# A change to a kernel

A Trainium2 kernel in raw Bass. Each change is traced through the code before it is run; then its result is given, and at the end why.

## The inputs

From the reference program:

~~~python
D_MODEL = 1024
BATCH = 1
SEQ = 2048
DEPTH = 1
DEC_BATCH = 8
DEC_SEQ = 8
PAST_LEN = 8192
PAGE_SIZE = 128
N_HEADS = 8
N_KV_HEADS = 2
HEAD_DIM = 64
GQA_GROUP = N_HEADS // N_KV_HEADS
N_IDX_HEADS = 8
D_IDX = 64
TOPK_MAX = 256
HGRN_HEADS = 4
HGRN_DK = 128
HGRN_DV = 128
HGRN_CHUNK = 64
NUM_BUCKETS = 32
MAX_EXACT = 16
MAX_DISTANCE = 128
ATTN_WIDTH = N_HEADS * HEAD_DIM
HGRN_WIDTH = HGRN_HEADS * HGRN_DV
MIX_WIDTH = ATTN_WIDTH + HGRN_WIDTH
D_FF = 4 * D_MODEL
QUERY_BLOCK = 128
EPS = 1e-6
kernel_name = "hymba_dsa_hgrn2_sandwich_step"
_drawn_inputs = setup_inputs
def setup_inputs(seed: int = 0) -> dict:
    key = jax.random.key(seed)
    ks = jax.random.split(key, 24)
    n_pages = PAST_LEN // PAGE_SIZE
    used = DEC_BATCH * n_pages
    n_phys = used + max(1, used // 4)
    proj = sum(_split_sizes())
    def nrm(k, shape, scale=1.0):
        return jax.random.normal(k, shape, dtype=jnp.float32) * scale
    def gain(k, shape):
        return 1.0 + nrm(k, shape, 0.02)
    page_table = jax.random.permutation(ks[0], n_phys)[:used].reshape(DEC_BATCH, n_pages).astype(jnp.int32)
    return {
        "x_prompt": nrm(ks[1], (BATCH, SEQ, D_MODEL)),
        "x_sample": nrm(ks[2], (DEC_BATCH, DEC_SEQ, D_MODEL)),
        "cache_k": nrm(ks[3], (DEPTH, n_phys, PAGE_SIZE, N_KV_HEADS, HEAD_DIM)),
        "cache_v": nrm(ks[4], (DEPTH, n_phys, PAGE_SIZE, N_KV_HEADS, HEAD_DIM)),
        "cache_idx_k": nrm(ks[5], (DEPTH, n_phys, PAGE_SIZE, D_IDX)),
        "state_hgrn": nrm(ks[6], (DEPTH, DEC_BATCH, HGRN_HEADS, HGRN_DK, HGRN_DV), 0.5),
        "page_table": page_table,
        "rel_bias": nrm(ks[7], (NUM_BUCKETS, N_HEADS), 0.5),
        "hgrn_lb_logits": nrm(ks[8], (DEPTH + 1, HGRN_HEADS * HGRN_DK)),
        "norm_pre_mix": gain(ks[9], (DEPTH, D_MODEL)),
        "norm_post_mix": gain(ks[10], (DEPTH, D_MODEL)),
        "norm_pre_mlp": gain(ks[11], (DEPTH, D_MODEL)),
        "norm_post_mlp": gain(ks[12], (DEPTH, D_MODEL)),
        "w_in": nrm(ks[13], (DEPTH, D_MODEL, proj), D_MODEL ** -0.5),
        "w_out": nrm(ks[14], (DEPTH, MIX_WIDTH, D_MODEL), MIX_WIDTH ** -0.5),
        "hgrn_out_norm": gain(ks[15], (DEPTH, HGRN_WIDTH)),
        "w_up": nrm(ks[16], (DEPTH, D_MODEL, D_FF), D_MODEL ** -0.5),
        "w_down": nrm(ks[17], (DEPTH, D_FF, D_MODEL), D_FF ** -0.5),
    }
def setup_inputs(seed=0):
    import zlib
    import numpy as np
    out = dict(_drawn_inputs(seed))
    spreads = {}
    factors = {'norm_post_mix': 10.737,
     'norm_pre_mlp': 37.81,
     'norm_post_mlp': 61.421,
     'hgrn_out_norm': 10.901,
     'rel_bias': 3.639,
     'cache_k': 3.232}
    for name, (base, spread) in spreads.items():
        noise = np.random.default_rng([zlib.crc32(name.encode()), seed]).standard_normal(out[name].shape)
        drawn = base * np.exp(spread * noise) if base else spread * noise
        out[name] = __import__('jax').numpy.asarray(drawn.astype(out[name].dtype))
    for name, factor in factors.items():
        out[name] = (out[name] * factor).astype(out[name].dtype)
    return out
~~~

## The kernel

This version passes the check below. Parts that the changes do not touch are left out, as marked.

~~~python
import math
from contextlib import ExitStack
import numpy as np
import concourse.bass as bass
from concourse import mybir
F32 = mybir.dt.float32
F32R = mybir.dt.float32r
BF16 = mybir.dt.bfloat16
I32 = mybir.dt.int32
ALU = mybir.AluOpType
ACT = mybir.ActivationFunctionType
AX = mybir.AxisListType
D = 1024
T = 2048
NS, TS = 8, 8
TA = T + NS * TS
P = 128
KD = D // P
HEADS, KVH, DH = 8, 2, 64
GROUP = HEADS // KVH
IH, DI = 8, 64
RH, DK = 4, 128
FF = 4 * D
PAST, PAGE = 8192, 128
# ... lines 25 to 27 left out
BUCKETS, MAX_EXACT, MAX_DIST = 32, 16, 128
C_Q, C_K, C_V, C_QI, C_KI, C_WI, C_RQ, C_RF, C_RI, C_RG, PROJ = np.cumsum(
# ... lines 30 to 33 left out
SKEW = 3 * P
LEVELS = 7
LEAST_K = 1e-37
ST = 512
NST = T // ST
class Chain:
    def __init__(self, eng, sem, base=0):
        self.eng, self.sem, self.base, self.n = eng, sem, base, 0
# ... lines 42 to 45 left out
def memory(nc, ctx):
    def sb(name, shape, dt=F32):
        return ctx.enter_context(nc.sbuf_tensor(name, shape, dt))
    def ps(name, shape, dt=F32):
        return ctx.enter_context(nc.psum_tensor(name, shape, dt))
    def sem(name):
        return nc.alloc_semaphore(name)
    return sb, ps, sem
# ... lines 54 to 56 left out
def projections(nc, io, sc, head):
    RAW = 3
# ... lines 59 to 67 left out
    with ExitStack() as ctx:
        sb, ps, sem = memory(nc, ctx)
# ... lines 70 to 73 left out
        ident = sb("identA", [P, P])
# ... lines 75 to 102 left out
        h_rdy, turned, h_hi, h_lo = sem("a_h"), sem("a_hTps"), sem("a_hThi"), sem("a_hTlo")
        sq_s, rs_s, rs_s_in, hs_rdy, turned_s, hs_hi, hs_lo = (sem(f"a_s_{n}") for n in ("sq", "rs", "rsin", "h", "ps", "hi", "lo"))
# ... lines 105 to 129 left out
        def wait_unit(eng, i, kind, n):
            if n < 3:
                eng.wait_ge(u_done, 3 * (NK * i + KINDS.index(kind)) + n + 1)
            else:
                eng.wait_ge(w_used, unit(i, kind, 3) + 1)
        def wait_sample(eng, kind):
            eng.wait_ge(s_done, KINDS.index(kind) + 1)
        def flat(a):
            return a.rearrange("p c t -> p (c t)")
        with nc.Block() as block:
            @block.sync
            def _(sp):
                cols = io["w_in"][0].rearrange("(k p) c -> p k c", p=P)
                def load(g):
# ... lines 144 to 155 left out
                    else:
                        c0 = {"rq": C_RQ, "rf": C_RF, "qi": C_QI, "ri": C_RI, "rg": C_RG}[kind]
                        sp.dma_start(raw[:, b, :].rearrange("p (k c) -> p k c", k=2), cols[:, own, c0:c0 + ST]).then_inc(w_in[b], 16)
# ... lines 159 to 226 left out
                sp.dma_start(ident[:, :], io["ident"]).then_inc(ident_in, 16)
# ... lines 228 to 258 left out
            def _(pool):
                pool.dma_start(xs[:, :], io["x_sample"].rearrange("b t (o d) -> (b t) o d", o=1)[:, 0, :]).then_inc(xs_in, 16)
                for i in range(1, NST):
                    pool.wait_ge(turned, KD * i)
# ... lines 263 to 284 left out
            def _(act):
# ... lines 286 to 306 left out
                def turned_high(i, k, b):
                    act.wait_ge(turned, KD * i + k + 1)
# ... lines 309 to 336 left out
                def sample(p):
                    def turned_rows(kind):
                        act.wait_ge(sT_ps, KINDS.index(kind) + 1)
# ... lines 340 to 344 left out
                    if p == 9:
                        act.wait_ge(sT_ps, KINDS.index("rg") + 1)
# ... lines 347 to 427 left out
            def _(dve):
# ... lines 429 to 459 left out
                def leave(i, kind, n):
                    wait_unit(dve, i, kind, n)
                    z = acc[:, bank(i, kind, n), :]
                    if kind == "kv":
# ... lines 464 to 466 left out
                        dve.sem_inc(kv_rdy, 1)
# ... lines 468 to 503 left out
                def sample(p):
                    if p == 4:
                        dve.wait_ge(sT_ps, 1)
                        keys_values(kvst_s, acc[0:SR, bank_s("kv"), :])
                        dve.sem_inc(kv_s_rdy, 1)
# ... lines 509 to 547 left out
                dve.sem_inc(lb_exp, 1)
# ... lines 549 to 601 left out
            def _(pe):
# ... lines 603 to 608 left out
                def turn(i, k, b):
                    for t in range(4):
                        mm = pe.transpose(acc[:, b, t * P:(t + 1) * P], xt[:, t, k * P:(k + 1) * P], ident[:, :])
                    mm.then_inc(turned, 1)
# ... lines 613 to 643 left out
                for t in range(4):
                    pe.wait_ge(h_rdy, t + 1)
                    for k in range(KD):
                        mm = pe.transpose(acc[:, k, t * P:(t + 1) * P], xt[:, t, k * P:(k + 1) * P], ident[:, :])
                        if t == 3:
                            mm.then_inc(turned, 1)
                for i in range(NST):
                    h = aT[:, i % 2, :, :, :]
                    for p in range(PER):
# ... lines 653 to 684 left out
                        if p in (5, 6):
                            c0 = 0 if p == 5 else 256
# ... lines 687 to 699 left out
                        if i == END - 1 and p == 18:
                            pe.wait_ge(hs_rdy, 1)
                            for k in range(KD):
                                pe.transpose(acc[:, 7, k * SR:(k + 1) * SR], xs[:, k * P:(k + 1) * P], ident[0:SR, 0:SR]).then_inc(turned_s, 1)
# ... lines 704 to 715 left out
def recurrence_prompt(nc, io, sc, gidx, gkv, ahead, head):
# ... lines 717 to 721 left out
    with ExitStack() as ctx:
        sb, ps, sem = memory(nc, ctx)
        qt, kt, bt, bk, vt, gt = (head[n] for n in ("r_q", "r_k", "r_b", "b_less_log_k", "r_v", "r_g"))
        ident, joined, second = (head[n] for n in ("identR", "level_mask_joined", "level_masks_second"))
# ... lines 726 to 734 left out
        S = sb("state", [P, RH, P])
# ... lines 736 to 738 left out
        lv = ps("levels", [P, 4, RH * P])
        pT, pO, pS = ps("kd_T", [P, RH * P]), ps("o", [P, 2, RH * P]), ps("s_new", [P, RH * P])
# ... lines 741 to 772 left out
        with nc.Block() as block:
            @block.sync
            def _(sp):
                def turned(dst, src, g, par, done):
                    sp.dma_start(dst[:, par, :, :], sc[src][:, :, bass.ds(g * P, P)].rearrange("h p t -> p h t")).then_inc(done[par], 16)
                def load_k(g, par):
                    turned(kt, "rkT", g, par, k_in)
                def load_b(g, par):
                    turned(bk, "rbkT", g, par, b_in)
                    turned(bt, "rbT", g, par, b_in)
                def load_qv(g, par):
                    turned(qt, "rqT", g, par, qv_in)
# ... lines 785 to 789 left out
                def store(g, par):
                    sp.wait_ge(mix_rdy, RH * g + RH)
                    sp.sem_inc(spare, 1)
                    sp.dma_start(sc["mix"][bass.ds(g * P, P), 512:1024],
                                 mx[:, par, :, :].rearrange("p h v -> p (h v)")).then_inc(mix_out[par], 16)
                for par in range(2):
                    sp.sem_inc(k_in[par], 16)
                    sp.sem_inc(b_in[par], 32)
                    sp.sem_inc(qv_in[par], 32)
                    sp.sem_inc(gate_rdy[par], 16)
                def index_inputs(r2):
                    if r2 == 0:
                        for dst, n in (("identX", "ident"), ("same_query", "same_query"), ("unseen", "unseen_new")):
# ... lines 803 to 805 left out
                    wsrc = sc["wi"][T:TA, :].rearrange("(j q) h -> h q j", q=TS)
                    for h in range(IH):
# ... lines 808 to 812 left out
                def next_inputs(g, par, before=None):
                    sp.wait_ge(lv_done, SLOTS * g + 1)
                    sp.sem_inc(spare, 1)
                    load_k(g + 2, par)
                    sp.wait_ge(exp_done, LEVELS * g + LEVELS)
                    sp.sem_inc(spare, 1)
# ... lines 819 to 823 left out
                    sp.sem_inc(spare, 1)
# ... lines 825 to 843 left out
            def _(pool):
                def body(g, j, par):
                    pool.wait_ge(b_in[par], 32 * j + 32)
                    pool.sem_inc(spare, 1)
                    for n in range(1, LEVELS):
# ... lines 849 to 854 left out
                        _, bs, ref = halves(flat(bt[:, par, :, :]), l)
# ... lines 856 to 870 left out
            def _(act):
# ... lines 872 to 887 left out
                def body(g, j, par):
                    first = isinstance(g, int) and g == 0
                    def decayed(h):
                        return act.activation(kd[:, h, :], bk[:, par, h, :], ACT.Exp, bias=bt[:, par, h, P - 1:P], scale=-1.0)
# ... lines 892 to 894 left out
                    act.activation(eb[:, par, :, :], bt[:, par, :, :], ACT.Exp).then_inc(eb_done, 1)
# ... lines 896 to 899 left out
                    for h in range(RH):
                        act.activation(X[:, ORDER[0], h * P:h * P + H], bk[:, par, h, 0:H], ACT.Exp, bias=bt[:, par, h, H - 1:H], scale=-1.0)
                        i = act.activation(X[:, ORDER[0], h * P + H:(h + 1) * P], bt[:, par, h, H:P], ACT.Exp, bias=mid[:, par, h:h + 1])
# ... lines 903 to 926 left out
            def _(dve):
# ... lines 928 to 930 left out
                dve.sem_inc(mix_out[1], 16)
# ... lines 932 to 941 left out
                def root_one(g):
                    dve.wait_ge(rs_done, 3 * g + 3)
                    dve.sem_inc(spare, 1)
                    dve.tensor_tensor(st[:, 2, :], st[:, 2, :], st[:, 1, :], ALU.mult).then_inc(vy_rdy, 1)
                def root_two(g):
                    dve.wait_ge(vy_rdy, g + 1)
                    dve.sem_inc(spare, 1)
                    dve.scalar_tensor_tensor(st[:, 3, :], st[:, 2, :], -3.0, st[:, 3, :], ALU.add, ALU.mult).then_inc(root_rdy, 1)
                def mix(g, j, par):
# ... lines 951 to 953 left out
                    dve.sem_inc(spare, 1)
# ... lines 955 to 957 left out
                def middle(g, j, par):
                    dve.wait_ge(b_in[par], 32 * j + 32)
                    dve.tensor_scalar(mid[:, par, :], bt[:, par, :, P // 2 - 1], -1.0, None, ALU.mult).then_inc(mid_rdy, 1)
                def body(g, j, par):
                    first = isinstance(g, int) and g == 0
                    q = qt[:, par, :, :]
                    def pick(slot):
                        dve.wait_ge(lv_done, SLOTS * g + slot + 1)
                        dve.wait_ge(cp_done, SLOTS * g + slot)
                        dve.sem_inc(spare, 1)
# ... lines 968 to 1020 left out
            def _(pe):
                def body(g, j, par):
# ... lines 1023 to 1040 left out
                    for slot in range(1, SLOTS):
# ... lines 1042 to 1047 left out
                        if slot == 3:
                            pe.wait_ge(kd_rdy, g + 1)
                            pe.wait_ge(kdn_rdy, g)
                            for h in range(RH):
                                kdt = pe.transpose(pT[:, h * P:(h + 1) * P], kd[:, h, :], ident[:, :])
# ... lines 1053 to 1068 left out
NT = T // P
FIRST = TOPK // P
SEARCHED = list(range(FIRST, NT))
NSRCH = len(SEARCHED)
# ... lines 1073 to 1075 left out
def split_search():
    cost, mine = {"dve": 4400.0, "act": 5500.0}, {"dve": [], "act": []}
    for i in sorted(SEARCHED, key=lambda i: -WIDTH[i]):
# ... lines 1079 to 1081 left out
        mine[who].append(i)
# ... lines 1083 to 1090 left out
HEAD_BYTES = 4 * sum(math.prod(shape[1:]) for _, shape, _ in HEAD_TILES)
def attention(nc, io, sc, head):
    with ExitStack() as ctx:
        sb, _, _ = memory(nc, ctx)
# ... lines 1095 to 1098 left out
        with ExitStack() as place:
            at = memory(nc, place)[0]
            at("ahead_skip", [P, SOFF[NT] + NEWC + 2 * T + 4 * IH * P + NT * IH + 3 * P + 64])
# ... lines 1102 to 1105 left out
        with ExitStack() as place:
# ... lines 1107 to 1109 left out
            entry = {"near": probs[:, 1, 1, :].rearrange("p (h w) -> p h w", h=HEADS),
                     "q": probs[:, 1, 2, 0:HEADS * P].rearrange("p (h t) -> p h t", h=HEADS),
                     "k": probs[:, 1, 2, HEADS * P:].rearrange("p (n t) -> p n t", n=KVH),
                     "v": probs[:, 1, 3, :].rearrange("p (i n d) -> p i n d", i=NT, n=KVH),
                     "ident": at("identP", [P, P])[:, :], "fold": at("foldP", [P, DH])[:, :]}
        own_semaphores(nc, recurrence_prompt, io, sc, gidx, gkv, ahead, head)
        with ExitStack() as pctx:
            score = memory(nc, pctx)[0]("score", [P, SOFF[NT]])
            with ExitStack() as sctx:
                sb = memory(nc, sctx)[0]
                score_s = sb("scoreS", [P, NEWC])
                first = {n: sb(n, shape, dt) for n, shape, dt in (
                    ("kiT", [P, T], F32), ("ki_high", [P, T], F32R), ("qi_rows", [P, 2, IH, P], F32), ("qi_parts", [P, 2, IH, P], F32R),
                    ("wi", [P, NT, IH], F32), ("later", [P, P], I32), ("bits", [P, 32], I32), ("bits_negated", [P, 32], I32),
                    ("fold", [P, P], F32), ("fold_twice", [P, P], F32))}
                own_semaphores(nc, index_sample, io, sc, score_s, gidx, first, ahead)
                own_semaphores(nc, score_prompt_and_search_sample, io, sc, score, score_s, keep, first)
                own_semaphores(nc, mark_sample, io, score_s, bad_s, keep)
            own_semaphores(nc, attend_sample_and_search_prompt, io, sc, bad_s, gkv, score, keep)
            own_semaphores(nc, mark_prompt_and_recur_sample, io, sc, score, keep, entry)
        own_semaphores(nc, attend_prompt, io, sc, probs, entry)
def load_index_queries(eng, sc, qr, n, done):
    i, b = SEARCHED[n], n % 2
    for half in range(2):
        src = sc["qiT"][:, 64 * half:64 * half + 64, i * P:(i + 1) * P].rearrange("b p t -> p b t")
        for r in range(0, P, 64):
            eng.dma_start(qr[r:r + 64, b, half:IH:2, :], src).then_inc(done, 16)
# ... lines 1137 to 1152 stand in the diff
        q_hi, q_lo = sem("i_q_hi"), sem("i_q_lo")
        rb, rb31 = sb("rel_bias", [BUCKETS, HEADS]), sb("rel_bias_far", [BUCKETS, HEADS])
        rbw = sb("rel_bias_wide", [BUCKETS, HEADS, P])
        boh = sb("bucket_of", [BUCKETS, SKEW])
        skew = sb("minus_bias", [P, HEADS, SKEW])
        b_const, b_wide, bt_ps, bt_rdy, sk_out = (sem("i_b_" + n) for n in ("const", "wide", "ps", "rdy", "out"))
        head_at = {24 + 14 * h: h for h in range(HEADS)}
        F_s, flip_s = keep["F_s"], keep["flip_s"]
        jd_s, ja_s = sb("junk_dve_s", [P, ND_S], BF16), sb("junk_act_s", [P, NA_S], BF16)
        fold, fold2, biti, bitn = (first[n] for n in ("fold", "fold_twice", "bits", "bits_negated"))
        cd, ca, sel_s = (sb(n, [P, 1]) for n in ("count_dve_s", "count_act_s", "keeps_s"))
        cand_s, ncand_s, kept_s = (sb(n, [P, 1], I32) for n in ("candidate_s", "minus_candidate_s", "kept_s"))
        cf_s, ncf_s = cand_s[:, :].bitcast(F32), ncand_s[:, :].bitcast(F32)
        cand_rdy, as_cnt, ds_cnt, folded, chain_s = (sem("i_s_" + n) for n in ("cand", "act", "dve", "folded", "chain"))
        ROUNDS, FOLD, UPDATE = 32, 5, 3
        units_wide = np.cumsum([0] + [w + 250 for i, c, w, h in UNITS])
        count_at = {r: int(np.searchsorted(units_wide, units_wide[-1] * r // ROUNDS, "right")) - 1 for r in range(ROUNDS)}
        for r in range(1, ROUNDS):
            count_at[r] = max(count_at[r], count_at[r - 1] + UPDATE + 1)
        assert count_at[ROUNDS - 1] < len(UNITS)
# ... lines 1173 to 1181 stand in the diff
                for n in range(2, NSRCH):
                    if n >= 4:
                        sp.wait_ge(q_lo, n - 3)
                    load_index_queries(sp, sc, qr, n, q_rdy[n % 2])
                sp.wait_ge(bt_rdy, HEADS)
                sp.dma_start(sc["skew"].rearrange("h p w -> p h w"), skew[:, :, :]).then_inc(sk_out, 16)
# ... lines 1188 to 1193 stand in the diff
                    pool.wait_ge(dots_done, tile_end[n - 2])
                    if n > 2:
                        pool.wait_ge(q_lo, n - 2)
                    pool.tensor_copy(qs[:, b, :, :], qr[:, b, :, :]).then_inc(q_hi, 1)
# ... lines 1198 to 1203 stand in the diff
                def fold_counts(r):
                    pe.wait_ge(as_cnt, r + 1)
# ... lines 1206 to 1211 stand in the diff
                        pe.wait_ge(q_lo, SEARCHED.index(i) - 1)
                    if u >= DB:
                        pe.wait_ge(relu_done, u - DB + 1)
                    if u - FOLD in round_of:
                        fold_counts(round_of[u - FOLD])
                    for c in range(0, wide, ST):
                        w = min(ST, wide - c)
                        k = slice(c0 + c, c0 + c + w)
# ... lines 1220 to 1225 stand in the diff
                        pe.matmul(bt, rbw[:, head_at[u], :], boh[:, :], start=True, stop=True).then_inc(bt_ps, 1)
                for r in LATE_FOLD:
                    fold_counts(r)
            @block.scalar
            def _(act):
                def count(r):
                    act.wait_ge(cand_rdy, r + 1)
                    act.wait_ge(as_cnt, r)
                    act.activation(ja_s[:, :], score_s[:, ND_S:NEWC], ACT.Sign, bias=ncf_s[:, 0:1], accum_out=ca[:, 0:1])\
                        .then_inc(as_cnt, 1)
                for u, (i, c0, wide, h) in enumerate(UNITS):
# ... lines 1237 to 1242 stand in the diff
            @block.vector
            def _(dve):
                link = Chain(dve, chain_s)
                def count(r):
                    dve.wait_ge(ds_cnt, r)
                    dve.tensor_scalar(jd_s[:, :], score_s[:, 0:ND_S], cf_s[:, 0:1], None, ALU.is_ge, ALU.add,
                                      accum_out=cd[:, 0:1]).then_inc(ds_cnt, 1)
                def update(r):
                    dve.wait_ge(folded, r + 1)
                    if r == 0:
                        link(dve.tensor_scalar(sel_s[:, :], pc, LEAST_S, None, ALU.is_ge))
                        link(dve.tensor_scalar(F_s[:, :], sel_s[:, :], -1.0, None, ALU.add))
                        link(dve.tensor_scalar(flip_s[:, :], sel_s[:, :], 2.0, -1.0, ALU.mult, ALU.add))
                    else:
                        link(dve.tensor_scalar(kept_s[:, :], pc, LEAST_S, None, ALU.is_ge))
# ... lines 1258 to 1260 left out
                    dve.sem_inc(cand_rdy, 1)
                link(dve.memset(cand_s[:, :], 0))
                link(dve.memset(ncand_s[:, :], 0))
                dve.sem_inc(cand_rdy, 1)
                dve.memset(sent[:, :], SENT).then_inc(z_rdy, 1)
                dve.wait_ge(z_rdy, 1)
                for u, (i, c0, wide, h) in enumerate(UNITS):
                    if u == min(head_at) - 8:
                        dve.wait_ge(b_const, 48)
                        dve.tensor_tensor(rb[:, :], rb31[:, :], rb[:, :], ALU.subtract).then_inc(b_wide, 1)
                        dve.wait_ge(b_wide, 1)
                        dve.tensor_copy(rbw[:, :, :], rb[:, :].rearrange("b (h o) -> b h o", o=1).to_broadcast([BUCKETS, HEADS, P]))\
                            .then_inc(b_wide, 1)
# ... lines 1274 to 1285 stand in the diff
                    if u in round_of:
                        count(round_of[u])
                    if u - 1 in head_at:
                        dve.wait_ge(bt_ps, head_at[u - 1] + 1)
                        dve.tensor_copy(skew[:, head_at[u - 1], :], bt).then_inc(bt_rdy, 1)
                for r in LATE_UPDATE:
                    update(r)
                dve.wait_ge(z_rdy, 1 + NSRCH)
def mark_prompt_and_recur_sample(nc, io, sc, score, keep, entry):
    LV = 3
    DT, AT_ = split_search()
    nd, columns = search_columns(DT, AT_)
    ACTS = slice(nd, nd + len(AT_))
    col = {i: n for n, i in enumerate(columns)}
    with ExitStack() as ctx:
        sb, ps, sem = memory(nc, ctx)
        F, flip = keep["F"], keep["flip"]
        Ff = F[:, :].bitcast(F32)
        jd = sb("junk_above", [P, T], BF16)
# ... lines 1305 to 1318 left out
        ident, lmask, ind = sb("identS", [P, P]), sb("level_masksS", [P, LEVELS + 1, P], I32), sb("seq_of", [NQ, NS])
# ... lines 1320 to 1324 left out
        lv, pK, pO, pR = ps("s_lv", [P, LV + 1, ST]), ps("s_pK", [NQ, ST]), ps("s_pO", [P, ST]), ps("s_pR", [NQ, ST])
# ... lines 1326 to 1332 left out
        TILES = SEARCHED[1:] + SEARCHED[:1]
        with nc.Block() as block:
            @block.sync
            def _(sp):
# ... lines 1337 to 1341 left out
                sp.dma_start(ident[:, :], io["ident"]).then_inc(ld, 16)
# ... lines 1343 to 1350 left out
                sp.dma_start(entry["near"], bass.AP(sc["skew"].tensor, P - 1, [[SKEW - 1, P], [P * SKEW, HEADS], [1, 2 * P]])).then_inc(entry_in, 16)
                sp.dma_start(entry["v"].rearrange("p i n d -> p i (n d)"), io["v_prompt"].rearrange("(i p) d -> p i d", p=P)).then_inc(entry_in, 16)
                sp.dma_start(entry["ident"], io["ident"]).then_inc(entry_in, 16)
# ... lines 1354 to 1356 left out
                for n, i in enumerate(TILES):
# ... lines 1358 to 1375 left out
            def _(act):
                def recurrence():
# ... lines 1378 to 1396 left out
                    act.sem_inc(a_st, 1)
# ... lines 1398 to 1414 left out
                for n, i in enumerate(TILES):
# ... lines 1416 to 1427 left out
            def _(dve):
# ... lines 1429 to 1435 left out
                def recurrence():
# ... lines 1437 to 1482 left out
                    dve.sem_inc(d_st, 99 - link.n)
# ... lines 1484 to 1493 left out
                for n, i in enumerate(AT_):
# ... lines 1495 to 1502 left out
                dve.sem_inc(F_rdy, 1)
# ... lines 1504 to 1508 left out
                dve.sem_inc(early_rdy, 1)
                for n, i in enumerate(TILES):
# ... lines 1511 to 1524 left out
            def _(pe):
                pe.wait_ge(ld, LOADED)
                pe.wait_ge(d_st, 12)
                for h in range(RH):
# ... lines 1529 to 1532 left out
                    mm = pe.transpose(pK[:, h * P:(h + 1) * P], kd[:, h, :], ident[:, :])
# ... lines 1534 to 1544 left out
                for h in range(RH):
                    mm = pe.transpose(pR[:, h * P:(h + 1) * P], oT[:, h * NQ:(h + 1) * NQ], ident[:, :])
# ... lines 1547 to 1555 left out
FPAIRS = FF // P // 2
def attend_prompt(nc, io, sc, E, entry):
    PAIRS = [(i, n) for i in range(NT) for n in range(KVH)]
    UNITS = [(i, GROUP * n + g) for i, n in PAIRS for g in range(GROUP)]
    with ExitStack() as ctx:
        sb, ps, sem = memory(nc, ctx)
        kT, kh = sb("kT", [P, KVH, T]), sb("k_high", [P, KVH, T], F32R)
        VS = sb("v_parts", [P, NT, KVH, 2, DH], F32R)
        qr, qs = sb("q_rows", [P, 2, HEADS, P]), sb("q_parts", [P, 2, HEADS, P], F32R)
        identr = sb("ident_rounded", [P, P], F32R)
        bias = sb("bias_parts", [P, 2, HEADS, 2 * P], F32R)
        near, V, k_first, ident, fold = (entry[n] for n in ("near", "v", "k", "ident", "fold"))
# ... lines 1568 to 1571 left out
        nmx, rs, rec = (sb(n, [P, 2, HEADS]) for n in ("minus_max", "row_sum", "one_over_sum"))
        om = sb("attn_rows", [P, 2, HEADS, DH])
        bad = sb("bad", [P, 2, T], BF16)
        lg = ps("minus_logits", [P, 3, ST])
        pT = ps("p_T", [P, 3, ST])
        pO = ps("attn", [P, 2, ST])
        k_rdy = sem("p_k")
        K_PIECES = (slice(0, ST), slice(ST, T))
# ... lines 1580 to 1585 left out
        k_hi, k_lo, q_hi, q_lo, v_hi, v_lo = (sem("p_" + n) for n in ("k_hi", "k_lo", "q_hi", "q_lo", "v_hi", "v_lo"))
# ... lines 1587 to 1590 left out
        steps = [(p, k) for p, (i, n) in enumerate(PAIRS) for k in range(i + 1)]
        first_step = np.cumsum([0] + [i + 1 for i, n in PAIRS]).tolist()
        chunks = [(u, c) for u, (i, h) in enumerate(UNITS) for c in range(0, WIDTH[i], ST)]
        first_chunk = [n for n, (u, c) in enumerate(chunks) if u % GROUP == 0 and c == 0] + [len(chunks)]
# ... lines 1595 to 1602 left out
        unit_end = [n + 1 for n, (u, c) in enumerate(chunks) if c + ST >= WIDTH[UNITS[u][0]]]
        ended = {first_step[p + 1] + 1: p for p in range(len(PAIRS))}
        turn_at, back_at = [], []
        for s in range(len(steps) + 4):
            if s < len(steps):
                turn_at.append(len(turn_at) + len(back_at))
            if s - 2 in ended:
                back_at.append(len(turn_at) + len(back_at))
        def freed(slot):
            if slot in turn_at:
                return "turned", turn_at.index(slot) + 1
            return "folded", back_at.index(slot) + 1
        def q_raw(i):
            return qr[:, i % 2, :, :] if i else entry["q"]
        with nc.Block() as block:
            @block.sync
            def _(sp):
                for i in range(NT):
# ... lines 1621 to 1625 left out
                    if i >= 2:
                        sp.wait_ge(q_lo, i - 1)
                        sp.wait_ge(m_rdy, unit_end[HEADS * (i - 1) - 1])
# ... lines 1629 to 1644 left out
            def _(pool):
# ... lines 1646 to 1688 left out
                for i in range(NT):
                    b = i % 2
                    pool.wait_ge(q_hi, i + 1)
                    pool.tensor_tensor(qs[64:P, b, :, :], q_raw(i)[64:P, :, :], qs[64:P, b, :, :].bitcast(F32),
                                       ALU.subtract).then_inc(q_lo, 1)
# ... lines 1694 to 1696 left out
                    pool.wait_ge(q_lo, i + 1)
                    for c in range(sum(WITH_TILE[:i]), sum(WITH_TILE[:i + 1])):
# ... lines 1699 to 1702 left out
            def _(pe):
# ... lines 1704 to 1706 left out
                def logits(n):
                    u, c = chunks[n]
                    i, h = UNITS[u]
                    if h == 0 and c == 0:
                        pe.wait_ge(q_lo, i + 1)
# ... lines 1712 to 1777 left out
            def _(act):
                def q_high(i):
                    if i:
                        act.wait_ge(q_rdy[i % 2], 64 * ((i + 1) // 2))
                    if i >= 2:
                        act.wait_ge(lg_done, unit_end[HEADS * (i - 1) - 1])
# ... lines 1784 to 1813 left out
                act.activation(identr[:, :], ident, ACT.Copy).then_inc(b_hi, 1)
                act.activation(bias[:, 0, :, :], near, ACT.Copy).then_inc(b_hi, 1)
# ... lines 1816 to 1835 left out
            def _(dve):
# ... lines 1837 to 1843 left out
                dve.tensor_tensor(bias[:, 1, :, :], near, bias[:, 0, :, :].bitcast(F32), ALU.subtract).then_inc(b_lo, 1)
                dve.wait_ge(b_lo, 1)
                def masked(n):
# ... lines 1847 to 1859 left out
                    if n + 1 == unit_end[u] and i >= 2:
                        dve.wait_ge(p_rdy, u - 2 * HEADS + 1)
# ... lines 1862 to 1904 left out
NQ = NS * TS
# ... lines 1906 to 1912 left out
def index_sample(nc, io, sc, score, gidx, first, ahead):
    NG, NB = 64, 3
    with ExitStack() as ctx:
        sb, ps, sem = memory(nc, ctx)
        ident, qb, wd, e2, W, kn, unseen, G = (ahead[n] for n in (
# ... lines 1918 to 1926 left out
        q_hi, q_lo, w_rdy, w_hi, w_lo = (sem("x_" + n) for n in ("qh", "ql", "w", "wh", "wl"))
# ... lines 1928 to 1930 left out
        keys_hi, keys_lo, prompt_q_hi, prompt_q_lo = (sem("x_p_" + n) for n in ("k_hi", "k_lo", "q_hi", "q_lo"))
        HT = T // 2
        SPLIT_K, SPLIT_Q = (24, 28), (36, 40)
        with nc.Block() as block:
            @block.sync
            def _(sp):
# ... lines 1937 to 1941 left out
                sp.dma_start(first["wi"][:, :, :], sc["wi"][0:T, :].rearrange("(i p) h -> p i h", p=P)).then_inc(const_in, 16)
# ... lines 1943 to 1954 left out
            def _(pe):
# ... lines 1956 to 1963 left out
                def dots(n):
                    if n == 0:
                        pe.wait_ge(q_lo, 1)
# ... lines 1967 to 2031 left out
            def _(dve):
# ... lines 2033 to 2039 left out
                for n in range(NG + 5):
                    if n == 2:
                        dve.wait_ge(q_hi, 1)
                        dve.tensor_tensor(q2[:, 1, :, :], qb[:, :, :], q2[:, 0, :, :].bitcast(F32), ALU.subtract).then_inc(q_lo, 1)
# ... lines 2044 to 2079 left out
def mark_sample(nc, io, score, bad, keep):
    NX, Y = NR // 2, 4
    NG = NX // Y
    with ExitStack() as ctx:
        sb, ps, sem = memory(nc, ctx)
# ... lines 2085 to 2087 left out
        before, own = sb("y_before", [P, NG, P]), sb("y_own", [P, 2, Y * P])
        total, upto, base, zero = (sb(n, [P, P]) for n in ("y_total", "y_upto", "y_base", "y_zero"))
# ... lines 2090 to 2095 left out
        pc, pp = ps("y_pc", [P, ST]), ps("y_pp", [P, 4, ST])
# ... lines 2097 to 2102 left out
        with nc.Block() as block:
# ... lines 2104 to 2108 left out
            def _(pe):
                pe.wait_ge(ld, 32)
                for n in range(2):
                    pe.wait_ge(d_cnt, n + 1)
                    pe.matmul(pc[:, 0:1], fold[:, :], cd[:, :], start=True, stop=True).then_inc(folded, 1)
# ... lines 2114 to 2128 left out
            def _(dve):
# ... lines 2130 to 2139 left out
                dve.sem_inc(F_rdy, 1)
# ... lines 2141 to 2176 left out
def attend_sample_and_search_prompt(nc, io, sc, bad, gkv, score, keep):
    RC = 16
    NCK = NR // 4
    KB, VB, TB = 4, 4, 4
    NPAIR = NS // 2
    LASTP = NCK // 4
    with ExitStack() as ctx:
        sb, ps, sem = memory(nc, ctx)
        ident = sb("identZ", [P, P])
# ... lines 2186 to 2189 left out
        K, V = sb("k_rows", [P, KB, RC * P]), sb("v_rowsS", [P, VB, RC * P])
        turned = sb("turned", [P, TB, ST])
        L = sb("logitsS", [P, PAST + TS])
# ... lines 2193 to 2235 left out
        with nc.Block() as block:
            @block.sync
            def _(sp):
                for dst, n in ((thr, "least_count"), (biti, "bits"), (bitn, "bits_negated")):
                    sp.dma_start(dst[:, :], io[n]).then_inc(search_rdy, 16)
                sp.dma_start(ident[:, :], io["ident"]).then_inc(id_rdy, 16)
# ... lines 2242 to 2249 left out
                for h in range(HEADS):
                    for r in (0, HQ):
                        sp.dma_start(bn[r + h * TS:r + (h + 1) * TS, :], bass.AP(sc["skew"].tensor, h * P * SKEW + P - 1,
                                                                                 [[SKEW - 1, TS], [1, P + TS]])).then_inc(new_rdy, 16)
# ... lines 2254 to 2259 left out
                sp.wait_ge(out, 16 * HEADS * NS)
# ... lines 2261 to 2287 left out
            def _(pe):
# ... lines 2289 to 2347 left out
                def turn_new(pair):
                    e = ev_n(pair)
                    bank_free(e)
                    pe.transpose(tz[0:TS, e % TB, 0:P], L[:, PAST:PAST + TS], ident[:, :]).then_inc(t_done, 1)
# ... lines 2352 to 2359 left out
                for phase in range(NPAIR + 1):
                    scores, weighs = phase < NPAIR, phase > 0
                    for x in range(NCK + 1):
                        for s in range(2):
                            if scores and x < NCK:
                                turn_k(phase, x, s)
                            if scores and x:
                                if phase == 0 and x == 1 and s == 0:
                                    pe.wait_ge(q_rdy, 16 * HEADS)
# ... lines 2369 to 2373 left out
                        if scores and x == NCK // 2:
                            if phase == 0:
                                pe.wait_ge(new_rdy, 16 * (2 + 2 * HEADS))
# ... lines 2377 to 2386 left out
            def _(act):
# ... lines 2388 to 2403 left out
                def copy(e, rows=P, w=ST):
# ... lines 2405 to 2407 left out
                    act.activation(turned[0:rows, e % TB, 0:w], tz[0:rows, e % TB, 0:w], ACT.Copy).then_inc(t_rdy, 1)
# ... lines 2409 to 2433 left out
            def _(dve):
                link, link_c = Chain(dve, chain), Chain(dve, chain_c)
                def update(r, g):
# ... lines 2437 to 2448 left out
                    if r < ROUNDS - 1:
                        link_c(dve.tensor_tensor(cand[:, c], F[:, c], biti[:, r:r + 1].to_broadcast([P, c.stop - c.start]), ALU.bitwise_xor))
                        dve.sem_inc(cand_rdy[g], 1)
                def rounds():
                    dve.wait_ge(search_rdy, 48)
                    link_c(dve.memset(cand[:, :], 0))
                    for g in range(2):
                        dve.sem_inc(cand_rdy[g], 1)
# ... lines 2457 to 2481 left out
                def finish(pair):
                    dve.wait_ge(o_done, pair + 1)
                    if pair:
                        dve.wait_ge(out, 32 * HEADS * pair)
# ... lines 2486 to 2493 left out
                for phase in range(NPAIR + 1):
# ... lines 2495 to 2504 left out
                    if phase < NPAIR:
                        dve.wait_ge(l_rdy, NCK * (phase + 1))
                        near = L[:, 0:PAST].rearrange("a (r p) -> a r p", p=P)[:, :, P - 2:P]
                        if phase == 0:
                            dve.wait_ge(new_rdy, 16 * (2 + 2 * HEADS))
# ... lines 2510 to 2522 left out
HALVES, QUADS = 2, KD // 2
ORDER_OF_PRODUCTS = ("P1", "P2", "P6", "P5", "P7", "P3", "P4")
NPROD = len(ORDER_OF_PRODUCTS)
# ... lines 2526 to 2536 left out
def output_and_mlp(nc, io, sc):
    TILES = NT + 1
    LOAD = 3
    SAMPLE = 0
    RAW, SLOTS, AHEAD, UP_BANKS = 12, NPROD, 5, 8
    UNITS = [(h, f) for h in range(HALVES) for f in range(FPAIRS)]
# ... lines 2543 to 2549 left out
    READY_AT = [n + 1 for n, piece in enumerate(PIECES) if piece[0] == "w"]
# ... lines 2551 to 2563 left out
    with ExitStack() as ctx:
        _, _, sem = memory(nc, ctx)
# ... lines 2566 to 2568 left out
        with ExitStack() as world:
            sb, ps, _ = memory(nc, world)
# ... lines 2571 to 2579 left out
            gain, ident, st = sb("gain_pre_mlp", [P, KD]), sb("identO", [P, P]), sb("stats_out", [P, 4, 2 * TILES])
            acc, tm, th = ps("out_acc", [P, 2, 2, ST]), ps("mix_turned", [P, 2 * ST]), ps("rows_turned", [P, 2 * ST])
        with ExitStack() as world:
            sb, ps, _ = memory(nc, world)
# ... lines 2584 to 2592 left out
        with ExitStack() as world:
            sb, ps, _ = memory(nc, world)
# ... lines 2595 to 2631 left out
        xs_hi, xs_lo, sz_rdy, z_turned, srelu_rdy, shid_rdy, hs_hi, hs_lo = (
            sem("d_s_" + n) for n in ("x_hi", "x_lo", "z", "turned", "relu", "hid", "h_hi", "h_lo"))
# ... lines 2634 to 2674 left out
        def adds(s):
# ... lines 2676 to 2703 left out
        with nc.Block() as block:
            @block.sync
            def _(sp):
# ... lines 2707 to 2752 left out
                sp.dma_start(ident[:, :], io["ident"]).then_inc(ident_in, 16)
# ... lines 2754 to 2775 left out
                for u in range(NU):
                    for i in range(NPROD):
                        upto = READY_AT[min(NPROD * u + i, len(READY_AT) - 1)] + RAW
# ... lines 2779 to 2890 left out
            def _(act):
# ... lines 2892 to 2983 left out
                def after(s, k):
                    for row in normed(s):
                        if row == "sample":
                            act.wait_ge(s_rows, 2)
                        else:
                            act.wait_ge(by_dve, adds(s))
# ... lines 2990 to 3072 left out
            def _(dve):
# ... lines 3074 to 3169 left out
                def out_of_bank(s):
# ... lines 3171 to 3176 left out
                    dve.wait_ge(by_dve, adds(s - ROWS_OF))
# ... lines 3178 to 3181 left out
                    elif i == P7:
                        dve.tensor_tensor(c22, c22, z, ALU.add).then_inc(by_dve, 1)
                        dve.wait_ge(by_dve, adds(s) - 1)
# ... lines 3185 to 3187 left out
                    elif i == P1:
                        dve.tensor_tensor(c11, c11, z, ALU.add).then_inc(by_dve, 1)
                        dve.wait_ge(by_dve, adds(s) - 3)
# ... lines 3191 to 3465 left out
def constants():
# ... lines 3467 to 3479 left out
    wide = lambda a: np.ascontiguousarray(np.broadcast_to(a, (P, len(a))))
# ... lines 3481 to 3508 left out
    io = dict(io)
# ... lines 3510 to 3515 left out
    io = views(io)
# ... lines 3517 to 3530 left out
    io = {n: nc.dram_tensor("in_" + n, a.shape, mybir.dt.from_np(a.dtype), kind="ExternalInput").ap() for n, a in arrays.items()}
    for n, shape in _OUTS:
        io[n] = nc.dram_tensor("out_" + n, shape, F32, kind="ExternalOutput").ap()
# ... lines 3534 to 3538 left out
~~~

## The check

Each version is built for the chip and then run in the instruction-level simulator with its race detector on. The run must end, and the outputs must be finite and agree with the reference within bounds. A version can fail by a data race, a semaphore race, a deadlock, NaN or inf, wrong values, a read of memory that it has not written, or a refusal by the build. The simulator fills memory that was never written with NaN and refuses most reads of bytes that still belong to an earlier tile. The race detector takes semaphore waits and drains, with what follows from them, as order. Queue order serves between TensorE's matmuls and transposes, except in the row-tile case below; on another engine it does not order a compute instruction's write after an earlier compute instruction's read, whatever the distance. It also counts as data races, when nothing orders them, two engines on one PSUM bank and 32-partition quadrant, reads included; two matmuls from different row tiles of one tiling mode into one bank and quadrant; and two Pool instructions in which different Q7 cores both read or both write the same 16 partitions, the cores being counted from each operand's start partition. A wait on an engine's compute instruction covers its earlier compute instructions. Most reads of SBUF or PSUM bytes last written under another tensor's name are refused, padding included.

## Change 1, to the kernel above

~~~diff
--- before.py
+++ after.py
@@ -1137,16 +1137,21 @@
 def score_prompt_and_search_sample(nc, io, sc, score, score_s, keep, first):
     UNITS = [(i, c, w, h) for i in SEARCHED for c, w in ([(0, WIDTH[i])] if WIDTH[i] <= 2 * ST else [(0, 2 * ST), (2 * ST, WIDTH[i] - 2 * ST)])
              for h in range(IH)]
+    ON_PE = 3
     tile_end = [n + 1 for n, (i, c, w, h) in enumerate(UNITS) if (h, c + w) == (IH - 1, WIDTH[i])]
     with ExitStack() as ctx:
         sb, ps, sem = memory(nc, ctx)
         kiT, kh, qr, qs, wi = (first[n] for n in ("kiT", "ki_high", "qi_rows", "qi_parts", "wi"))
-        RB, DB = 3, 3
+        RB, DB = 4, 3
+        LAG = 2
         R = sb("relu", [P, RB, 2 * ST])
         sent = sb("sentinel", [P, P])
         later = first["later"]
         dots = ps("dots", [P, DB, 2 * ST])
-        pc, bt = ps("folded_counts", [P, ST])[:, 0:1], ps("bias_turned", [P, ST])[:, 0:SKEW]
+        small, part = ps("counts_and_bias", [P, ST]), ps("first_heads", [P, ST])
+        pc, bt = small[:, SKEW:SKEW + 1], small[:, 0:SKEW]
+        ident, spread = sb("identI", [P, P]), sb("wi_spread", [P, 2, ON_PE, P])
+        id_in, spread_rdy, part_done = sem("i_ident"), sem("i_spread"), sem("i_part")
         z_rdy = sem("i_zero")
         q_rdy = [sem(f"i_q{b}") for b in range(2)]
         dots_done, relu_done, acc_done = sem("i_dots"), sem("i_relu"), sem("i_acc")
@@ -1173,9 +1178,12 @@
         round_of = {u: r for r, u in count_at.items()}
         LATE_FOLD = [r for r, u in count_at.items() if u + FOLD >= len(UNITS)]
         LATE_UPDATE = [r for r, u in count_at.items() if u + UPDATE >= len(UNITS)]
+        def on_pe(upto):
+            return sum(1 for i, c, w, h in UNITS[:max(upto, 0)] if h < ON_PE)
         with nc.Block() as block:
             @block.sync
             def _(sp):
+                sp.dma_start(ident[:, :], io["ident"]).then_inc(id_in, 16)
                 sp.dma_start(rb[:, :], io["rel_bias"]).then_inc(b_const, 16)
                 sp.dma_start(rb31[:, :], io["rel_bias"][BUCKETS - 1:BUCKETS, :].to_broadcast([BUCKETS, HEADS])).then_inc(b_const, 16)
                 sp.dma_start(boh[:, :], io["bucket_of"]).then_inc(b_const, 16)
@@ -1188,6 +1196,15 @@
                 sp.wait_ge(sk_out, 16)
             @block.gpsimd
             def _(pool):
+                def spread_weights(n):
+                    if n >= 2:
+                        pool.wait_ge(q_lo, n - 1)
+                        pool.wait_ge(part_done, on_pe(tile_end[n - 2]))
+                    for h in range(ON_PE):
+                        pool.tensor_scalar(spread[:, n % 2, h, :], ident[:, :], wi[:, SEARCHED[n], h:h + 1], None, ALU.mult).then_inc(spread_rdy, 1)
+                pool.wait_ge(id_in, 16)
+                spread_weights(0)
+                spread_weights(1)
                 for n in range(2, NSRCH):
                     b = n % 2
                     pool.wait_ge(q_rdy[b], 64 * (n // 2))
@@ -1198,6 +1215,7 @@
                     pool.wait_ge(q_hi, n - 1)
                     pool.tensor_tensor(qs[64:P, b, :, :], qr[64:P, b, :, :], qs[64:P, b, :, :].bitcast(F32),
                                        ALU.subtract).then_inc(q_lo, 1)
+                    spread_weights(n)
                 pool.wait_ge(q_lo, NSRCH - 2)
             @block.tensor
             def _(pe):
@@ -1206,6 +1224,17 @@
                     pe.wait_ge(ds_cnt, r + 1)
                     pe.matmul(pc, fold2[:, :], cd[:, :], start=True, stop=False)
                     pe.matmul(pc, fold[:, :], ca[:, :], start=False, stop=True).then_inc(folded, 1)
+                def add_on_pe(u):
+                    i, c0, wide, h = UNITS[u]
+                    if h >= ON_PE:
+                        return
+                    n, w = SEARCHED.index(i), min(ST, wide)
+                    pe.wait_ge(relu_done, u + 1)
+                    if h == 0:
+                        pe.wait_ge(spread_rdy, ON_PE * (n + 1))
+                        if u:
+                            pe.wait_ge(acc_done, u - IH + ON_PE + 1)
+                    pe.matmul(part[:, 0:w], spread[:, n % 2, h, :], R[:, u % RB, 0:w], start=(h == 0), stop=(h == ON_PE - 1)).then_inc(part_done, 1)
                 for u, (i, c0, wide, h) in enumerate(UNITS):
                     b = SEARCHED.index(i) % 2
                     if h == 0 and c0 == 0 and SEARCHED.index(i) >= 2:
@@ -1220,6 +1249,8 @@
                         pe.matmul(dots[:, u % DB, c:c + w], qs[:, b, h, :], kh[:, k], start=True, stop=False)
                         mm = pe.matmul(dots[:, u % DB, c:c + w], qs[:, b, h, :], kiT[:, k].bitcast(F32R), start=False, stop=True)
                     mm.then_inc(dots_done, 1)
+                    if u >= LAG:
+                        add_on_pe(u - LAG)
                     if u in head_at:
                         pe.wait_ge(b_wide, 2)
                         pe.wait_ge(bt_rdy, head_at[u])
@@ -1237,6 +1268,7 @@
                     act.wait_ge(dots_done, u + 1)
                     if u >= RB:
                         act.wait_ge(acc_done, u - RB + 1)
+                        act.wait_ge(part_done, on_pe(u - RB + 1))
                     act.activation(R[:, u % RB, 0:wide], dots[:, u % DB, 0:wide], ACT.Relu).then_inc(relu_done, 1)
                     if u in round_of:
                         count(round_of[u])
@@ -1274,12 +1306,24 @@
                     if u - UPDATE in round_of:
                         update(round_of[u - UPDATE])
                     s, r = score[:, SOFF[i] + c0:SOFF[i] + c0 + wide], R[:, u % RB, 0:wide]
+                    near, far = slice(0, min(ST, wide)), slice(ST, wide)
+                    w = wi[:, i, h:h + 1]
                     dve.wait_ge(relu_done, u + 1)
-                    if h == 0:
-                        dve.tensor_scalar(s, r, wi[:, i, h:h + 1], None, ALU.mult).then_inc(acc_done, 1)
+                    dve.wait_ge(acc_done, u)
+                    if h < ON_PE and wide <= ST:
+                        dve.sem_inc(acc_done, 1)
+                    elif h == 0:
+                        dve.tensor_scalar(s[:, far], r[:, far], w, None, ALU.mult).then_inc(acc_done, 1)
+                    elif h < ON_PE:
+                        dve.scalar_tensor_tensor(s[:, far], r[:, far], w, s[:, far], ALU.mult, ALU.add).then_inc(acc_done, 1)
+                    elif h == ON_PE:
+                        dve.wait_ge(part_done, on_pe(u))
+                        adds = [dve.scalar_tensor_tensor(s[:, near], r[:, near], w, part[:, near], ALU.mult, ALU.add)]
+                        if wide > ST:
+                            adds.append(dve.scalar_tensor_tensor(s[:, far], r[:, far], w, s[:, far], ALU.mult, ALU.add))
+                        adds[-1].then_inc(acc_done, 1)
                     else:
-                        dve.wait_ge(acc_done, u)
-                        dve.scalar_tensor_tensor(s, r, wi[:, i, h:h + 1], s, ALU.mult, ALU.add).then_inc(acc_done, 1)
+                        dve.scalar_tensor_tensor(s, r, w, s, ALU.mult, ALU.add).then_inc(acc_done, 1)
                     if (h, c0 + wide) == (IH - 1, WIDTH[i]):
                         dve.wait_ge(acc_done, u + 1)
                         dve.copy_predicated(score[:, SOFF[i + 1] - P:SOFF[i + 1]], later[:, :], sent[:, :]).then_inc(z_rdy, 1)
~~~

### Trace

1. The hunks in order.
- Hunk 1: `ON_PE = 3`, `RB` 3 to 4, `LAG = 2`. `pc` and `bt` move from two PSUM tensors into one, `small` [128, 512]: `bt` is columns 0:384, `pc` column 384. New PSUM tensor `part`, SBUF `ident`, `spread` [128, 2, 3, 128], semaphores `id_in`, `spread_rdy`, `part_done`.
- Hunk 2: helper `on_pe`; SP loads `ident`.
- Hunk 3: Pool builds `spread` for tiles 0 and 1. Hunk 4: `spread_weights(n)` per tile.
- Hunks 5 and 6: `add_on_pe(u - LAG)` accumulates heads 0 to 2 into `part`.
- Hunk 7: ScalarE waits on `part_done` before reusing an `R` slot.
- Hunk 8: VectorE splits into near and far columns and reads `part` at `h == 3`.

2. PSUM space. `dots` [128, 3, 1024] fp32 is 12 KiB, 6 banks. `small` and `part` are 2 KiB each. The total is 8 banks, as before. SBUF grows by 4096 (`R`) + 512 (`ident`) + 3072 (`spread`) = 7680 bytes per partition; the phase total cannot be formed, since `SOFF`, `NEWC` and `WIDTH` stand in left-out lines.

3. Operands. Pool's `tensor_scalar` touches SBUF only. VectorE's `scalar_tensor_tensor` at `h == 3` takes one PSUM tensor input, `part`, which the Trainium skill, "PSUM — Partial Sum Buffer", allows. The new matmul has fp32 operands and at most 512 columns in one bank. `ident` is written by the DMA and Pool waits `id_in >= 16`.

4. `part`. Head 0 starts the group, head 2 stops it. For u = 8 (head 0 of the second group), PE waits `acc_done >= 8 - 8 + 3 + 1 = 4`, the increment of unit 3, which sits on the last of `adds`, after the read of `part`. VectorE at u = 11 waits `part_done >= on_pe(11) = 6`, the matmul of unit 10. Both directions are ordered. The last two units are heads 6 and 7, so ending the loop without `add_on_pe` for them loses nothing. `spread[:, b, h, :]` is diagonal in the query index, so `part` holds the weighted sum; values agree.

5. `R` with four slots. PE issues `add_on_pe(0)` at u = 2, needing `relu_done >= 1` and `spread_rdy >= 3`; no cycle. `acc_done` increments, including `dve.sem_inc`, each follow `wait_ge(acc_done, u)`, so they stay ordered.

6. `spread`. For n = 2 Pool waits `part_done >= on_pe(tile_end[0])` before overwriting slot 0. PE at the start of tile 2 needs `q_lo >= 1`, which Pool increments before `spread_weights(2)`; the last PE-side head of tile 0 was issued by then. No deadlock. Tiles 0 and 1 issue six Pool instructions in a row with no wait, each reading `ident` over the same partitions; operands all start at partition 0, so each core keeps its own 16 partitions. That closes under the check's counting.

7. The shared bank: is any access to `pc` ordered against accesses to `bt`? Both span all 128 partitions of one bank. The Trainium skill, "PSUM — Partial Sum Buffer", states that two engines on one bank and quadrant collide even at disjoint columns, and the check counts that as a data race. The accesses:
- PE writes `pc` in `fold_counts(r)` at u = `count_at[r] + 5`, after waits on `as_cnt` and `ds_cnt`.
- VectorE reads `pc` in `update(r)` at its u = `count_at[r] + 3`, after `folded >= r + 1`.
- PE writes `bt` at u in {24, 38, 52, 66, 80, 94, 108, 122}, after `b_wide` and `bt_rdy >= head`.
- VectorE copies `bt` at its u = that + 1, after `bt_ps`.

8. What PE knows of VectorE at unit u. It waits `relu_done >= u - 2` at the top, and in `add_on_pe` for `relu_done >= u - 1`. ScalarE's unit u - 2 waited `acc_done >= u - 5`, so PE knows VectorE finished at best unit u - 6. The `acc_done` wait at head 0 gives unit (u - 2) - 5, no later. `fold_counts(r)` also learns of VectorE's `count(r)` at unit `count_at[r]`.

9. Case A: PE writes `bt` at U, VectorE reads `pc` at c + 3, with c = `count_at[r]`. The read follows the fold at PE unit c + 5. If U < c + 5 the `bt` write precedes the fold in queue order and is covered. If U >= c + 5, PE must know VectorE finished unit c + 3, needing U - 6 >= c + 3, so U >= c + 9, or the next round's fold wait (`ds_cnt`) before U, at c' + 5 <= U. VectorE also must not be ordered before by `bt_ps`; it waits on that only at U + 1, after the read, which orders nothing for the read. So U in c + 5 to c + 8 with no next fold yet issued is a race.

10. Case B: VectorE copies `bt` at the end of its unit U + 1; PE writes `pc` at F = c + 5 > U. Order needs c > U + 1 (at c = U + 1, `count` precedes the copy in program order, so `ds_cnt` does not cover it). For c in U - 4 to U + 1, the fold is unordered from PE's side. From VectorE's side: the copy follows the fold only if `update(r)` at c + 3 <= U + 1, c <= U - 2. So c in {U - 1, U, U + 1} races.

11. Numbers. With widths 128(i + 1) for tiles 2 to 15 (`WIDTH` and `TOPK` are left out), six tiles give one chunk and eight give two: 22 × 8 = 176 units, 32 rounds, spacing at least 4 and about 5.5. Let f be the last round with c_f <= U - 5. Case A is avoided only if c_f <= U - 9. Then the next count lies in U - 4 or later, and case B requires no count in U - 1 to U + 1. Gaps must be 5 or more with the next count in U - 4 to U - 2 and the one after at U + 2 or later. That is a narrow alignment. Around U = 24: the total weight is 8 × 128 × 133 + 176 × 250 = 180192, 5631 per round. Cumulative: unit 8 at 5072, 16 at 11168, 24 at 18288, 32 at 26432. Counts: r1 = 8, r2 = 16, r3 = 16 + 5725/890 = 22, r4 = 24 + 4236/1018 = 28. For U = 24: c_f = 16, and U = c + 8. PE's `bt` write at unit 24 follows `add_on_pe(22)`, which returns early (head 6), so PE knows only `relu_done >= 22`, hence VectorE unit 17; the read of `pc` is at VectorE unit 19. The fold of round 3 comes at unit 27. Nothing orders the pair.

12. Written bits: each `pc` group's two matmuls are adjacent and `bt` is a single start-and-stop matmul, so no group is broken.

13. Weighing. The shared bank gives PE and VectorE unordered accesses to one bank and quadrant, first expected at the `bt` matmul of unit 24 against `update(2)`, with seven more bias points as further chances. SBUF space could not be summed and ranks below it. The forecast is a data race.

Verdict before the run: it fails with a data race (chance of passing: 4 in 100).

### Result

The version failed with a data race.

~~~text
PsumBankConflict: PSUM bank conflict (core 0): PE WRITE(counts_and_bias) and the earlier DVE READ(counts_and_bias) both use PSUM bank 6, partitions 0-31, and nothing orders them: the earlier instruction is DVE instruction #1073 and engine PE is only synchronized with DVE instructions through #1071.
Prior Instruction I-12344 : DVE TensorScalarPtr wait:S[i_s_folded]>=3 out=[dt.int32@kept_s_set:[[1, 128], [1, 1]]] in=[dt.float32@counts_and_bias_set+384:[[512, 128], [1, 1]], -5889] op0=AluOpType.is_ge reverse0=False op1=AluOpType.bypass reverse1=False apply_transpose=False is_tensor_scalar_addr=False is_scalar_tensor_tensor=False is_tensor_tensor_scan=False negate_second_output=False  update:S[i_s_chain]++1
Current Instruction I-10454 :  PE Matmult wait:S[i_b_rdy]>=0 out=[dt.float32@counts_and_bias_set:[[512, 128], [1, 384]]] in=[dt.float32@bucket_of_set:[[384, 32], [1, 384]], dt.float32@rel_bias_wide_set:[[1024, 32], [1, 128]]] start_tensor_calc=True stop_tensor_calc=True tile_size=(32, 128) tile_position=(0, 0)  update:S[i_b_ps]++1
~~~

## Trying a fix

Steps 7 to 11 found it: PE's WRITE is the `bt` matmul of unit 24 (`i_b_rdy>=0`), DVE's READ is `update(2)` on column 384 (`i_s_folded>=3`), #1073 against #1071. Both directions need waits, and the `bt` copy must precede later rounds' updates, or those waits deadlock.

~~~diff
--- before.py
+++ after.py
@@ -1222,4 +1222,5 @@
                 def fold_counts(r):
                     pe.wait_ge(as_cnt, r + 1)
+                    pe.wait_ge(bt_rdy, sum(1 for v in head_at if v < count_at[r] + FOLD))
                     pe.wait_ge(ds_cnt, r + 1)
                     pe.matmul(pc, fold2[:, :], cd[:, :], start=True, stop=False)
@@ -1255,4 +1256,5 @@
                         pe.wait_ge(b_wide, 2)
                         pe.wait_ge(bt_rdy, head_at[u])
+                        pe.wait_ge(cand_rdy, 1 + sum(1 for v in count_at.values() if v + FOLD <= u))
                         pe.matmul(bt, rbw[:, head_at[u], :], boh[:, :], start=True, stop=True).then_inc(bt_ps, 1)
                 for r in LATE_FOLD:
@@ -1330,7 +1332,7 @@
                     if u in round_of:
                         count(round_of[u])
-                    if u - 1 in head_at:
-                        dve.wait_ge(bt_ps, head_at[u - 1] + 1)
-                        dve.tensor_copy(skew[:, head_at[u - 1], :], bt).then_inc(bt_rdy, 1)
+                    if u + 2 in head_at:
+                        dve.wait_ge(bt_ps, head_at[u + 2] + 1)
+                        dve.tensor_copy(skew[:, head_at[u + 2], :], bt).then_inc(bt_rdy, 1)
                 for r in LATE_UPDATE:
                     update(r)
~~~

PE writes `bt` at U only after the updates of all folds issued, and folds only after all issued `bt` are copied. VectorE copies at the end of unit U - 2: updates of folds up to U come before, later ones after. PE's end of unit U needs `relu_done >= U - 1` and older `acc_done` counts, so no cycle is found. Risks are `link`, whose wait stands in left-out lines, and a fault hidden after unit 24. A pass is likely. Chance of passing: 82 in 100.

The patched version passed the check.

The run bears out both waits together with the moved copy; none was tested alone, and the patched version was not run on a chip. It cures the fault: the shared bank stays, and accesses to `pc` and `bt` are ordered both ways. It gives up overlap: PE waits for the last folded round's update before `bt`, and VectorE waits at the end of unit U - 2 for PE's unit U. No other printed line here needs mending.

## Why change 1 failed

The rule, from the check and from the Trainium skill, "PSUM — Partial Sum Buffer": two engines on one bank and quadrant need an order even at disjoint columns. Before the change, `folded_counts` and `bias_turned` had a bank each, so the chains for the counts and for the bias needed no order between them.

A chip is exposed too: by that page, overlapping accesses raise `PSUM_COLLISION` (status 1004) and reads return wrong data; whether these two overlap on a chip is not run.

The trace in hindsight. The forecast was right. Step 11 decided it and named the reported pair. Its sums recount correctly, but rested on guessed `WIDTH` and `TOPK`; the instruction numbers of the message fit the guess.

Steps 8 and 9 missed a path. "At best unit u - 6" and "U in c + 5 to c + 8 ... is a race" overlook ScalarE's `count(r + 1)`, which waits `cand_rdy` after `update(r)`: with the next count at c + 4, U = c + 8 is likely ordered (`Chain` lines left out). Step 11's "Case A is avoided only if c_f <= U - 9" carries the same gap. At unit 24 the path does not help: `count(3)` follows unit 22. The patched version makes PE wait on `cand_rdy` itself.

The SBUF doubt is settled: the build accepted the kernel.

To carry over. When a change packs two PSUM tensors into one bank, list every TensorE write and VectorE or ScalarE access of both and find a semaphore chain for each cross pair that two different engines make in one quadrant, since disjoint columns of one bank and quadrant still conflict.
